# Transformer layer: attention, product-key expert lookup, gated mixing, output projection

A Trainium2 kernel in Tile, and a series of changes to it. Each change is traced through the code, then its result is given.

A `Stream` of steps drives the weight work: each step's `prep` loads weights and splits them into high and low parts, and its `mm` issues the matmuls into PSUM banks. A `Background` object runs generators between steps, so softmax, top-k, gate and list work is traced among the matmuls. In the expert phase `gate_gen` builds gates in `GB`, `store_gen` copies them to columns 256 to 511 of `AG` in DRAM, `UStep` writes activations to columns 0 to 255, and `lists_gen` sorts the 16384 experts into `listD` and `listI`. Each `VStep` gathers rows of `AG` and `expert_v` through `listI` and accumulates into eight banks, with a conditional block for the blocks that the fixed schedule skips. The framework derives every semaphore from the tile accesses in traced order and gives a tile its slot at its first write.

## The inputs

The reference program's inputs, by name, type and shape:

~~~text
x: float32 [1, 256, 2048]
p: float32 [1, 1, 256, 256]
positions: int32 [1, 256]
mix_norm_gain: float32 [1, 2048]
w_in: float32 [1, 2048, 2112]
w_pool: float32 [1, 4, 256, 256]
pool_scale: float32 [1, 1024]
q_lat_gain: float32 [1, 512]
kv_lat_gain: float32 [1, 512]
w_uq: float32 [1, 512, 1536]
w_ukv: float32 [1, 512, 2048]
q_norm_gain: float32 [1, 192]
k_norm_gain: float32 [1, 192]
w_out: float32 [1, 2048, 2048]
ffn_norm_gain: float32 [1, 2048]
w_pq: float32 [1, 2048, 2048]
sub_k1: float32 [1, 8, 128, 128]
sub_k2: float32 [1, 8, 128, 128]
expert_u: float32 [1, 16384, 2048]
expert_v: float32 [1, 16384, 2048]
ple_norm_gain: float32 [1, 2048]
w_ple_gate: float32 [1, 2048, 2048]
w_ple_proj: float32 [1, 256, 2048]
norm_g_2: float32 [1, 2048]
w_in_2: float32 [1, 2048, 11264]
q_norm_g_2: float32 [1, 128]
k_norm_g_2: float32 [1, 128]
sgu_norm_g_2: float32 [1, 128]
w_spatial_2: float32 [1, 8, 128, 128]
b_spatial_2: float32 [1, 8, 128]
w_proj_a_2: float32 [1, 1024, 2048]
w_proj_b_2: float32 [1, 1024, 2048]
w_out_2: float32 [1, 2048, 2048]
~~~

## The kernel

This version passes the check below. Parts that the changes do not touch are left out, as marked.

~~~python
import math
from itertools import islice
from contextlib import ExitStack
import numpy as np
import concourse.bass as bass
import concourse.tile as tile
from concourse import mybir
from concourse._compat import with_exitstack
from concourse.masks import make_identity
F32 = mybir.dt.float32
F32R = mybir.dt.float32r
BF16 = mybir.dt.bfloat16
I32 = mybir.dt.int32
U32 = mybir.dt.uint32
AF = mybir.ActivationFunctionType
OP = mybir.AluOpType
AX = mybir.AxisListType.X
EPS = 1e-6
GC1 = math.sqrt(2.0 / math.pi)
GC3 = GC1 * 0.044715
NEG = -3.0e38
NE = 128
WB = 4
NF = 8
NFU = 64
WA, WB0, WB1 = 82, 27, 111
class Background:
    def __init__(self):
        self.gens, self.credit = [], 0.0
    def add(self, g):
        self.gens.append(g)
    def one(self):
        if not self.gens:
            return 0.0
        try:
            c = next(self.gens[0])
            return 1.0 if c is None else c
        except StopIteration:
            self.gens.pop(0)
            return 0.0
    def run(self, budget):
        self.credit = min(self.credit, 0.0) + budget
        while self.credit > 0 and self.gens:
            self.credit -= self.one()
    def drain(self):
        while self.gens:
            self.one()
        self.credit = 0.0
class Stream:
    def __init__(self):
        self.steps, self.ip, self.im = [], 0, 0
    def prep(self):
        while self.ip < len(self.steps) and self.ip <= self.im + self.steps[self.ip].la:
            if sum(s.nw for s in self.steps[self.im:self.ip + 1]) > WB:
                break
            self.steps[self.ip].prep()
            self.ip += 1
    def adv(self, n, bg=None, budget=1.0):
        for _ in range(n):
            self.prep()
            self.steps[self.im].mm()
            self.im += 1
            if bg is not None:
                bg.run(budget)
# ... lines 65 to 71 left out
def tile_kernel(ctx: ExitStack, tc: tile.TileContext, A, out, dbg=None):
    nc = tc.nc
    V, S, T, G, SP = nc.vector, nc.scalar, nc.tensor, nc.gpsimd, nc.sync
    PS = bass.MemoryType.PSUM
    dbg = dbg or {}
    const = ctx.enter_context(tc.tile_pool(name="const", bufs=1))
    wp = ctx.enter_context(tc.tile_pool(name="wp", bufs=1))
    xp = ctx.enter_context(tc.tile_pool(name="xp", bufs=1))
    psp = ctx.enter_context(tc.tile_pool(name="psp", bufs=4, space=PS))
    ctx.enter_context(tc.manual_schedule())
    def raw_tile():
        return wp.tile([128, 2048], F32, tag="raw", name="raw", bufs=3)
    def wh_tile():
        return wp.tile([128, 1024], F32R, tag="wh", name="wh", bufs=WB)
    def wl_tile():
        return wp.tile([128, 1024], F32R, tag="wl", name="wl", bufs=WB)
    def bank(tag):
        return psp.tile([128, 512], F32, tag=tag, name=tag)
    def dump(name, ap):
        if name in dbg:
            SP.dma_start(dbg[name], ap)
    def split(hi, lo, src):
        S.activation(hi, src, AF.Copy)
        V.tensor_tensor(lo, src, hi.bitcast(F32), op=OP.subtract)
# ... lines 96 to 100 left out
    def rms_gen(y, ssq, n, inv):
        m = const.tile([128, 16], F32, tag="rs_m", name="rs_m", bufs=2)[:, :n]
        ti = const.tile([128, 16], I32, tag="rs_i", name="rs_i", bufs=2)[:, :n]
        b = const.tile([128, 16], F32, tag="rs_b", name="rs_b", bufs=2)[:, :n]
# ... lines 105 to 113 left out
    h = const.tile([128, 2, 2048], F32, name="h")
    ident = const.tile([128, 128], F32, name="ident")
    make_identity(nc, ident)
    gc = const.tile([128, 92], F32, name="gc")
    gst = const.tile([16, 128], F32, name="gst")
    def load_x(c0, c1):
        SP.dma_start(h[:, :, c0:c1], A["x"][0, :, c0:c1].rearrange("(b p) c -> p b c", p=128))
    load_x(0, 256)
    S.dma_start(gst, A["mix_norm_gain"][0].rearrange("(k p) -> k p", p=128))
    warm = const.tile([128, 1], F32, name="warm")
# ... lines 124 to 128 left out
    g2t = const.tile([76, 128], F32, name="gst2")
# ... lines 130 to 153 left out
    def gains_gen():
        pt = bank("ms")
        T.transpose(pt[:, :76], g2t, ident[:76, :76])
        S.activation(gc[:, 16:92], pt[:, :76], AF.Copy)
        yield 0.3
    def gcol(name, k=0):
        return gc[:, cols[name] + k:cols[name] + k + 1]
    def bcast(ap, n):
        return bass.AP(tensor=ap.tensor, offset=ap.offset, ap=[[0, 128], [1, n]])
    junk = const.tile([128, 512], BF16, name="junk")
    strm = Stream()
    bg = Background()
    class GStep:
        def __init__(self, g, k):
            self.g, self.k = g, k
            self.la = 3
            self.nw = 2 if g.ncols > 1024 else 1
        def prep(self):
            g, k = self.g, self.k
            if k % g.kper == 0:
                n = min(g.kper, g.nk - k)
                raw = raw_tile()[:, :n * g.ncols].rearrange("p (k c) -> p k c", k=n)
                if g.blocked:
                    r0 = k // 8 * 1024
                    src = g.W[r0:r0 + 1024].rearrange("(q b i) c -> q i b c", q=4, b=8)
                    for q in range(4):
                        SP.dma_start(raw[32 * q:32 * q + 32],
                                     src[q][:, k % 8:k % 8 + n, g.col0:g.col0 + g.ncols])
                else:
                    src = g.W[(g.k0 + k) * 128:(g.k0 + k + n) * 128, g.col0:g.col0 + g.ncols]
                    SP.dma_start(raw, src.rearrange("(k p) c -> p k c", p=128))
                g.raw = raw
            raw = g.raw[:, k % g.kper, :]
            self.w = []
            cut = g.chunks[0][1] if self.nw == 2 else g.ncols
            for b0, b1 in ((0, cut), (cut, g.ncols))[:self.nw]:
                hi, lo = wh_tile()[:, :b1 - b0], wl_tile()[:, :b1 - b0]
                split(hi, lo, raw[:, b0:b1])
                self.w += [(hi[:, c0 - b0:c0 - b0 + sz], lo[:, c0 - b0:c0 - b0 + sz]) for c0, sz in g.chunks
                           if b0 <= c0 < b1]
        def mm(self):
            g, k = self.g, self.k
            if k == 0:
                g.acc = [[bank(g.tags[c]) for c in range(len(g.chunks))] for tb in range(2)]
            first, last = k == 0, k == g.nk - 1
            for tb in range(2):
                xh, xl = g.lhs(k, tb)
                for c, (c0, sz) in enumerate(g.chunks):
                    hi, lo = self.w[c]
                    o = g.acc[tb][c][:, :sz]
                    T.matmul(o, xh, hi, start=first, stop=False)
                    T.matmul(o, xh, lo, start=False, stop=False)
                    T.matmul(o, xl, hi, start=False, stop=last)
            if last:
                for tb in range(2):
                    for c, (c0, sz) in enumerate(g.chunks):
                        g.evac(tb, c0, sz, g.acc[tb][c][:, :sz])
                if g.after:
                    g.after()
    class Group:
        pass
    C1024 = [(0, 512), (512, 512)]
    def gemm(W, nk, col0, chunks, lhs, evac, k0=0, kper=2, tags=("acc", "acc", "ms"), after=None, blocked=False):
        g = Group()
        g.W, g.nk, g.col0, g.chunks, g.lhs, g.evac, g.k0, g.kper, g.tags, g.after, g.blocked = (
            W, nk, col0, chunks, lhs, evac, k0, kper, tags, after, blocked)
        g.ncols = sum(s for _, s in chunks)
        for k in range(nk):
            strm.steps.append(GStep(g, k))
    xt = {}
    def new_xt():
        xt["h"] = xp.tile([128, 16, 256], F32R, tag="xh", name="xh")
        xt["l"] = xp.tile([128, 16, 256], F32R, tag="xl", name="xl")
    def lhs_pair(hi, lo):
        return lambda k, tb: (hi()[:, k, tb * 128:(tb + 1) * 128], lo()[:, k, tb * 128:(tb + 1) * 128])
    lhs_x = lhs_pair(lambda: xt["h"], lambda: xt["l"])
    home = {}
    def transposed(src, col, hi, lo, j, n=2, blocked=False):
        pt = bank("ms")
        if blocked:
            g = home["gath"].tile([128, n, 2, 128], F32, tag="gath", name="gath", bufs=1)
# ... lines 235 to 246 left out
    def xt_gen(gname, j0, j1):
        for j in range(j0, j1):
            transposed(h, lambda k: gcol(gname, k), xt["h"], xt["l"], j, blocked=gname == "ffn")
            yield
    def flat(t):
        return t.rearrange("p a b -> p (a b)")
    def small(name, n):
        return const.tile([128, n], F32, name=name)
    ssp = {n: const.tile([128, 2, 4], F32, name=f"ss_{n}") for n in ("mix", "ffn", "ple", "n2")}
    rr = {n: small(f"r_{n}", 2) for n in ("mix", "ffn", "ple", "n2")}
    def square_part(name, tb, c0):
        S.activation(junk, h[:, tb, c0:c0 + 512], AF.Square, accum_out=ssp[name][:, tb, c0 // 512:c0 // 512 + 1])
    def finish_gen(name):
        ss = const.tile([128, 2], F32, tag="ss2", name="ss2", bufs=2)
        V.tensor_reduce(ss, ssp[name], AX, OP.add)
        yield from rms_gen(rr[name], ss, 2, 1.0 / 2048)
# ... lines 263 to 271 left out
    def nothing():
        pass
    p1 = ExitStack()
    mx = p1.enter_context(tc.tile_pool(name="mx", bufs=1))
    home["gath"] = mx
    def m8(shape, dt=F32, name="m8"):
        return mx.tile(shape, dt, tag="m8", name=name, bufs=7)
    lat = m8([128, 2, 1024], name="lat")
    krope = mx.tile([128, 2, 64], F32, name="krope")
    xpool = m8([128, 2, 1024], name="xpool")
    band = m8([128, 4, 384], name="band")
    r_lat = mx.tile([128, 4], F32, name="r_lat")
    L = {}
    tabs = {n: mx.tile([128, 2, 64], F32, name=n) for n in ("qc", "qs", "kc", "ks")}
# ... lines 286 to 291 left out
    def ev_pool(tb, c0, sz, ps):
        S.activation(xpool[:, tb, c0:c0 + sz], ps, AF.Copy, scale=rr["mix"][:, tb:tb + 1])
    def ev_q(i):
        def f(tb, c0, sz, ps):
            S.activation(L["q"][tb].rearrange("p h d -> p (h d)")[:, 768 * i + c0:768 * i + c0 + sz], ps, AF.Copy,
                         scale=r_lat[:, tb:tb + 1])
        return f
    def ev_kv(base):
        def f(tb, c0, sz, ps):
            S.activation(L["kv"][:, tb].rearrange("p h d -> p (h d)")[:, base + c0:base + c0 + sz], ps, AF.Copy,
                         scale=r_lat[:, 2 + tb:3 + tb])
        return f
    def ev_h(base, ss=None):
        def f(tb, c0, sz, ps):
            d = h[:, tb, base + c0:base + c0 + sz]
# ... lines 307 to 311 left out
    C512 = [(0, 512)]
    def ev_pool_at(base):
        return lambda tb, c0, sz, ps: ev_pool(tb, base + c0, sz, ps)
    gemm(A["w_in"][0], 16, 0, C512, lhs_x, ev_pool_at(0), kper=4)
# ... lines 316 to 346 left out
    X = {}
    def setup_pool():
        rg = mx.tile([128, 2, 64], F32, name="rg")
        G.dma_start(rg[:, 0], bcast(A["q_norm_gain"][0, 128:192], 64))
        G.dma_start(rg[:, 1], bcast(A["k_norm_gain"][0, 128:192], 64))
        posi = mx.tile([128, 2], I32, name="posi")
        G.dma_start(posi, A["positions"][0].rearrange("(b p) -> p b", p=128))
        inv = mx.tile([128, 32], F32, name="inv")
# ... lines 355 to 368 left out
    def trig_gen():
        posf = mx.tile([128, 2], F32, name="posf")
        V.tensor_copy(posf, X["posi"])
        ang = mx.tile([128, 2, 32], F32, name="ang")
# ... lines 373 to 375 left out
        MAGIC = 12582912.0
# ... lines 377 to 379 left out
        trig = mx.tile([128, 2, 2, 32], F32, name="trig")
        kk = mx.tile([128, 2, 32], F32, name="kk")
# ... lines 382 to 425 left out
    ssl = mx.tile([128, 6], F32, name="ssl")
# ... lines 427 to 448 left out
    L["kv"] = mx.tile([128, 2, 8, 256], F32, name="kv")
    def pool_gen():
        dT = xp.tile([128, 8, 256], F32, tag="xh", name="dT")
        wpool = L["wpool"]
        yp = xp.tile([128, 2, 8, 256], F32R, tag="xl", name="yp")
# ... lines 454 to 474 left out
    qkr = {n: mx.tile([128, 4, 256], F32, name=n) for n in ("qTr", "kTr")}
    rqk = {n: mx.tile([128, 2, 8], F32, name=n) for n in ("rq", "rk")}
    ssh = mx.tile([128, 2, 8], F32, name="ssh")
    sqp = mx.tile([128, 8, 64], F32, name="sqp")
    def sumsq(src, n):
        for tb in range(2):
            for hd in range(8):
                S.activation(junk[:, :n], src[tb][:, hd, 0:n], AF.Square, accum_out=ssh[:, tb, hd:hd + 1])
                if hd % 2:
                    yield 0.7
    def rotate(dst, x, ct, st, tmp):
        n = x.shape[1]
        cb = ct[:, None, :].to_broadcast([128, n, 64])
# ... lines 488 to 491 left out
        V.tensor_tensor(dst[:, :, 32:64], dst[:, :, 32:64], tmp[:, :, 0:32], op=OP.add)
    def nope_T(dst, src, colname, hd):
        pt = bank("ms")
        for i in range(2):
            for tb in range(2):
                T.transpose(pt[:, i * 256 + tb * 128:i * 256 + (tb + 1) * 128], src[tb][:, hd + i, 0:128], ident)
        S.activation(dst[:, hd:hd + 2, :].rearrange("p a b -> p (a b)"), pt, AF.Copy, scale=gcol(colname))
    def rope_T(dst, rot, j):
        pt = bank("ms")
        for i in range(2):
# ... lines 502 to 524 left out
    krot = mx.tile([128, 2, 64], F32, name="krot")
# ... lines 526 to 551 left out
    mask1 = mx.tile([128, 256], F32, name="mask1")
    G.memset(mask1, 0.0)
    G.memset(mask1[0:64, 192:256], -1e30)
    def softmax(pool, s, ps, rcol, mask, n):
        V.scalar_tensor_tensor(s[:, :n], ps, rcol, mask[:, 256 - n:256], op0=OP.mult, op1=OP.add)
        nm = pool.tile([128, 2], F32, tag="nm", name="nm", bufs=6)
        V.tensor_reduce(nm[:, 0:1], s[:, :n], AX, OP.max, negate=True)
        return nm
    def softmax2(s, nm, n):
        S.activation(s[:, :n], s[:, :n], AF.Exp, bias=nm[:, 0:1], accum_out=nm[:, 1:2])
        V.reciprocal(nm[:, 1:2], nm[:, 1:2])
        S.activation(s[:, :n], s[:, :n], AF.Copy, scale=nm[:, 1:2])
    def probs_T(pool, s0, s1):
# ... lines 565 to 568 left out
        pT = pool.tile([128, 384], F32, tag="pT", name="pT", bufs=2)
# ... lines 570 to 572 left out
    def att_gen():
        rq, kv = rqk["rq"], L["kv"]
        sv, nv, pv = {}, {}, {}
        def scores(hd):
# ... lines 577 to 584 left out
            sv[hd] = [mx.tile([128, 256], F32, tag=f"s{tb}", name=f"s{tb}", bufs=3) for tb in range(2)]
            nv[hd] = [softmax(mx, sv[hd][tb], ps[:, tb * 256:tb * 256 + 128 * (tb + 1)], rq[:, tb, hd:hd + 1], mask1,
                              128 * (tb + 1)) for tb in range(2)]
        def exps(hd):
            for tb in range(2):
                softmax2(sv[hd][tb], nv[hd][tb], 128 * (tb + 1))
        def probs(hd):
            pv[hd] = probs_T(mx, *sv[hd])
# ... lines 593 to 616 left out
    for k in range(8):
        while odone[0] <= k:
            bg.one()
        strm.adv(1, bg, 1.5)
    bg.drain()
    dump("oth", ot["h"].bitcast(F32))
    strm.adv(2)
# ... lines 624 to 626 left out
    strm.adv(6, bg, 1.1)
    bg.drain()
    bg.add(xt_gen("ffn", 4, 8))
    bg.add(squares_gen("ffn", nothing))
    p1.close()
    dump("h1", h)
    dr = ctx.enter_context(tc.tile_pool(name="dr", bufs=1, space=bass.MemoryType.DRAM))
    hD = dr.tile([128, 2, 2048], F32, name="hD")
    G.dma_start(hD, h)
    if "stop1" in dbg:
        bg.drain()
        return
    p2 = ExitStack()
    tk = p2.enter_context(tc.tile_pool(name="tk", bufs=1))
    home["gath"] = tk
    big = p2.enter_context(tc.tile_pool(name="big", bufs=1))
    GB = big.tile([128, NE, 64], F32, name="GB")
    pq2 = [h[:, :, 1024 * i:1024 * i + 1024] for i in range(2)]
    skT = GB[:, 64:96, :].rearrange("p a b -> p (a b)").rearrange("p (s n) -> p s n", s=16)
    AG = dr.tile([NE * 128, 512], F32, name="AG")
    listD = dr.tile([NE * 128, 64], F32, name="listD")
    xf = big.tile([128, NF, 256], F32, name="xf")
    def t1(dt, name):
        return tk.tile([128, 256], dt, tag="t1", name=name, bufs=5)
    def g2(shape, dt=F32, name="g2"):
        return tk.tile(shape, dt, tag="g2", name=name, bufs=5)
    iota = tk.tile([128, 16], F32, name="iota")
    G.iota(iota, pattern=[[1, 16]], base=0, channel_multiplier=0, allow_small_or_imprecise_dtypes=True)
    r_bc = tk.tile([128, 256], F32, name="r_bc")
    iotaf = tk.tile([128, 128], F32, name="iotaf")
    G.iota(iotaf, pattern=[[1, 128]], base=0, channel_multiplier=0, allow_small_or_imprecise_dtypes=True)
    eT = tk.tile([128, 2, 256], F32, name="eT")
    gT = tk.tile([128, 256], F32, name="gT")
    vsel2 = [tk.tile([128, 8, 16], F32, name=f"vsel{s}") for s in range(2)]
    i122 = [[tk.tile([128, 8, 16], F32, name=f"i{s}{b}") for s in range(2)] for b in range(2)]
    csel2 = [tk.tile([128, 8, 16], U32, name=f"csel{s}") for s in range(2)]
    esel = [tk.tile([128, 128], F32, name=f"e{s}") for s in range(2)]
    gsel = tk.tile([128, 128], F32, name="gsel")
    pcol = tk.tile([128, 1], F32, name="pcol")
    G.iota(pcol, pattern=[[0, 1]], base=0, channel_multiplier=1, allow_small_or_imprecise_dtypes=True)
    idf = tk.tile([128, 192], F32, name="idf")
    G.iota(idf, pattern=[[128, 192]], base=0, channel_multiplier=1, allow_small_or_imprecise_dtypes=True)
    posU = tk.tile([128, 128], U32, name="posU")
    listI = tk.tile([128, 128], U32, name="listI")
    flag = tk.tile([1, 4], F32, name="flag")
    flagI = tk.tile([1, 1], I32, name="flagI")
    gap = tk.tile([1, 1], F32, name="gap")
    ubank = [bank("acc") for _ in range(3)]
    cnt = bank("acc")
    PP = {}
    steps = {}
    class UStep:
        def __init__(self, f):
            self.f = f
            self.nf = NF if f < NFU else 0
            self.nw = 1 if self.nf == 8 else 2
            self.la = 1
            self.uT = None
            steps[f] = self
        def load(self):
            e = self.f * 128
            raw = raw_tile().rearrange("p (g c) -> p g c", g=4)
            src = A["expert_u"][0, e:e + 128, :].rearrange("(g j) (s q c) -> s q j g c", g=4, s=2, q=4)
            for i in range(8):
                s, q = i // 4, i % 4
                SP.dma_start(raw[32 * q:32 * q + 32, :, 256 * s:256 * s + 256], src[s, q])
            self.raw = raw
        def turn(self):
            self.load()
            uT = big.tile([128, 16, 4, 32], F32, tag="uT", name="uT", bufs=2)
            V.transpose(uT.rearrange("p b g j -> p g b j"), self.raw.rearrange("p g (b i) -> p g b i", i=32))
            self.uT = uT.rearrange("p b g j -> p (b g j)")
        def prep(self):
            if self.uT is None:
                self.turn()
            n = (16 - self.nf) * 128 // self.nw
            self.u = []
            for i in range(self.nw):
                hi, lo = wh_tile()[:, :n], wl_tile()[:, :n]
                S.activation(hi, self.uT[:, self.nf * 128 + i * n:self.nf * 128 + (i + 1) * n], AF.Copy)
                self.u.append((hi, lo))
            if self.f + 1 < NE:
                steps[self.f + 1].turn()
            for i, (hi, lo) in enumerate(self.u):
                V.tensor_tensor(lo, self.uT[:, self.nf * 128 + i * n:self.nf * 128 + (i + 1) * n], hi.bitcast(F32),
                                op=OP.subtract)
        def mm(self):
            acc = ubank[self.f % 3][:, 0:256]
            for k in range(self.nf):
                T.matmul(acc, self.uT[:, k * 128:(k + 1) * 128], xf[:, k, :], start=(k == 0), stop=False)
            per = (16 - self.nf) // self.nw
            for k in range(self.nf, 16):
                hi, lo = self.u[(k - self.nf) // per]
                c = slice((k - self.nf) % per * 128, ((k - self.nf) % per + 1) * 128)
                T.matmul(acc, hi[:, c], xt["h"][:, k, :], start=(k == 0), stop=False)
                T.matmul(acc, hi[:, c], xt["l"][:, k, :], start=False, stop=False)
                T.matmul(acc, lo[:, c], xt["h"][:, k, :], start=False, stop=(k == 15))
            u_finish()
            a = t1(F32, "ga")
            S.activation(a, acc, AF.Square)
            V.scalar_tensor_tensor(a, a, GC1 / GC3, acc, op0=OP.add, op1=OP.mult)
            pend.append((self.f, acc, a))
    pend = []
    def u_finish():
        if not pend:
            return
        f, x, a = pend.pop()
        S.activation(a, a, AF.Tanh, scale=GC3)
        V.scalar_tensor_tensor(a, a, 1.0, x, op0=OP.add, op1=OP.mult)
        G.dma_start(AG[f * 128:f * 128 + 128, 0:256], a)
    class VStep:
        la = 1
        nw = 2
        acc = None
        def __init__(self, b, tbs, first, last, rest=None):
            self.b, self.tbs, self.first, self.last, self.rest = b, tbs, first, last, rest
        @staticmethod
        def tiles():
            ag = tk.tile([128, 512], F32, tag="o1", name="ag", bufs=3)
            return ag, raw_tile()[:, 0:2048], t1(F32R, "ph"), t1(F32R, "pl")
        def prep(self):
            idx = bass.IndirectOffsetOnAxis(ap=listI[:, self.b:self.b + 1], axis=0)
            if self.rest:
                ag, raw, ph, pl = self.rest
            else:
                ag, raw, ph, pl = self.tiles()
            G.indirect_dma_start(out=ag, out_offset=None, in_=AG[:, :], in_offset=idx)
            G.indirect_dma_start(out=raw, out_offset=None, in_=A["expert_v"][0], in_offset=idx)
            c = slice(128 * self.tbs[0], 128 * self.tbs[-1] + 128)
            V.tensor_tensor(ag[:, c], ag[:, c], ag[:, 256 + c.start:256 + c.stop], op=OP.mult)
            split(ph[:, c], pl[:, c], ag[:, c])
            self.p = (ph, pl)
            self.w = []
            for c in range(2):
                if self.rest:
                    hi, lo = [xt[n].rearrange("p k t -> p (k t)")[:, c * 1024:(c + 1) * 1024] for n in "hl"]
                else:
                    hi, lo = wh_tile()[:, :1024], wl_tile()[:, :1024]
                split(hi, lo, raw[:, c * 1024:(c + 1) * 1024])
                self.w += [(hi[:, i * 512:(i + 1) * 512], lo[:, i * 512:(i + 1) * 512]) for i in range(2)]
        def mm(self):
            if VStep.acc is None:
                VStep.acc = [[bank("acc" if tb == 0 else "ms") for c in range(4)] for tb in range(2)]
            ph, pl = self.p
            for tb in self.tbs:
                t = slice(tb * 128, (tb + 1) * 128)
                first, last = tb in self.first, tb in self.last
                for c in range(4):
                    o = VStep.acc[tb][c]
                    T.matmul(o, ph[:, t], self.w[c][0], start=first, stop=False)
                    T.matmul(o, ph[:, t], self.w[c][1], start=False, stop=False)
                    T.matmul(o, pl[:, t], self.w[c][0], start=False, stop=last)
    def v_order():
        both = list(range(WB0, WA))
        one = [x for ab in zip(range(WB0), range(WA, WA + WB0)) for x in ab] + list(range(WA + WB0, WB1))
        out, nb, no = [], 0, 0
        while nb < len(both) or no < len(one):
            if no >= len(one) or nb * len(one) <= no * len(both) and nb < len(both):
                out.append((both[nb], (0, 1)))
                nb += 1
            else:
                out.append((one[no], (0,) if one[no] < WA else (1,)))
                no += 1
        i = max(i for i, (b, tbs) in enumerate(out) if len(tbs) == 2)
        return out[:i] + out[i + 1:] + [out[i]]
    for f in range(NE):
        strm.steps.append(UStep(f))
    def sk_gen():
        sk = raw_tile().rearrange("p (a b) -> p a b", a=16)
        S.dma_start(sk[:, 0:8], A["sub_k1"][0].rearrange("h n d -> n h d"))
        S.dma_start(sk[:, 8:16], A["sub_k2"][0].rearrange("h n d -> n h d"))
        yield
        pt = bank("ms")
        for tb in range(2):
            T.transpose(pt[:, tb * 128:(tb + 1) * 128], rr["ffn"][:, tb:tb + 1].to_broadcast([128, 128]), ident)
        V.tensor_copy(r_bc, pt[:, 0:256])
        yield
        yield
        yield
        for j in range(4):
            pt = bank("ms")
            for i in range(4):
                T.transpose(pt[:, i * 128:(i + 1) * 128], sk[:, 4 * j + i, :], ident)
            S.activation(skT[:, 4 * j:4 * j + 4, :].rearrange("p a b -> p (a b)"), pt, AF.Copy)
            yield
    def p_gen():
        pin = g2([128, 2, 256], name="pin")
        S.dma_start(pin, A["p"][0, 0].rearrange("(b p) c -> p b c", p=128))
        PP["h"] = g2([128, 2, 256], F32R, "pph")
        PP["l"] = g2([128, 2, 256], F32R, "ppl")
        yield 3.0
        pt = bank("ms")
        for kk in range(2):
            for tb in range(2):
                T.transpose(pt[:, kk * 256 + tb * 128:kk * 256 + (tb + 1) * 128],
                            pin[:, tb, kk * 128:(kk + 1) * 128], ident)
        split(flat(PP["h"]), flat(PP["l"]), pt)
        yield
    def scores_gen(grp):
        for h2 in range(2):
# ... lines 827 to 839 left out
            for tb in range(2):
                ps = bank("ms")
                for i in range(2):
                    for side in range(2):
                        T.matmul(ps[:, (2 * i + side) * 128:(2 * i + side + 1) * 128],
                                 qT[i][:, side, tb * 128:(tb + 1) * 128],
                                 skT[:, side * 8 + 4 * grp + 2 * h2 + i, :], start=True, stop=True)
                S.activation(pq2[grp][:, tb, h2 * 512:h2 * 512 + 512], ps, AF.Copy)
                yield 0.5
    def pairs_gen(tb, grp):
        for h2 in range(2):
            s = pq2[grp][:, tb, h2 * 512:h2 * 512 + 512].rearrange("p (a b) -> p a b", a=4)
            yield from topk_pair(tb, 4 * grp + 2 * h2, s)
    def top16(vals, idx, src, n):
        tmp = g2([128, 256], name="mr")[:, :n]
        V.max(vals[:, 0:8], src)
        V.max_index(idx[:, 0:8], vals[:, 0:8], src)
        V.match_replace(tmp, vals[:, 0:8], src, NEG)
        V.max(vals[:, 8:16], tmp)
        V.max_index(idx[:, 8:16], vals[:, 8:16], tmp)
    def topk_pair(tb, h0, s):
        vsel, i12, csel = vsel2[tb], i122[tb], csel2[tb]
        for i in range(2):
            hd = h0 + i
            v12 = tk.tile([128, 2, 16], F32, tag="v12", name="v12", bufs=2)
            ix = tk.tile([128, 2, 16], U32, tag="ix", name="ix", bufs=2)
            for side in range(2):
                top16(v12[:, side], ix[:, side], s[:, 2 * i + side, :], 128)
                V.tensor_copy(i12[side][:, hd, :], ix[:, side])
                yield 1.05
            cand = g2([128, 16, 16], name="cand")
            V.tensor_tensor(cand, v12[:, 0][:, :, None].to_broadcast([128, 16, 16]),
                            v12[:, 1][:, None, :].to_broadcast([128, 16, 16]), op=OP.add)
            top16(vsel[:, hd], csel[:, hd], cand.rearrange("p a b -> p (a b)"), 256)
            yield 2.1
    def topk_gen(tb):
        vsel, i12, csel = vsel2[tb], i122[tb], csel2[tb]
        ci = csel.rearrange("p a b -> p (a b)")
        rc = tk.tile([128, 128], U32, tag="rc", name="rc", bufs=1)
        rf = tk.tile([128, 8, 16], F32, tag="rf", name="rf", bufs=1)
        for side in range(2):
            if side == 0:
                V.tensor_scalar(rc, ci, 4, None, op0=OP.logical_shift_right)
            else:
# ... lines 884 to 896 left out
        sm = tk.tile([128, 8], F32, tag="sm", name="sm", bufs=2)
# ... lines 898 to 912 left out
    def gate_gen(t0, cost):
        def one_hots(b):
            o1 = tk.tile([128, 4, 128], F32, tag="o1", name="o1", bufs=3)
            o2 = tk.tile([128, 4, 128], F32, tag="o2", name="o2", bufs=3)
            for j in range(4):
                t = 4 * b + j
                S.activation(o2[:, j], iotaf, AF.Square, bias=eT[:, 1, t:t + 1])
                V.tensor_scalar(o1[:, j], iotaf, eT[:, 0, t:t + 1], gT[:, t:t + 1], op0=OP.is_equal, op1=OP.mult)
            S.activation(flat(o2), flat(o2), AF.Relu, scale=-1.0, bias=1.0)
            return o1, o2
        def products(b, oh):
            acc = bank("ms")
            o1, o2 = oh
            for j in range(4):
                T.matmul(acc[:, j * 128:(j + 1) * 128], o2[:, j], o1[:, j], start=True, stop=True)
            for j in range(4):
                t = (4 * b + j) % 128
                T.matmul(cnt[:, 128 * tb:128 * tb + 128], o2[:, j].bitcast(BF16)[:, 1::2], o1[:, j].bitcast(BF16)[:, 1::2],
                         start=(t == 0), stop=(t == 127))
            return acc
        def place(b, acc):
            S.activation(GB[:, :, 4 * b:4 * b + 4], acc.rearrange("p (t f) -> p f t", t=4), AF.Copy)
        tb, b0 = t0 // 128, t0 // 4
        ohs = []
        for i in range(2):
            ohs.append(one_hots(b0 + i))
            yield cost
        for b in range(16):
            acc = products(b0 + b, ohs.pop(0))
            if b < 14:
                ohs.append(one_hots(b0 + b + 2))
            yield cost
            place(b, acc)
    def store_gen(t0, cost):
        dst = AG.rearrange("(f e) c -> e f c", e=128)
        for i in range(16):
            G.dma_start(dst[:, 8 * i:8 * i + 8, 256 + t0:320 + t0], GB[:, 8 * i:8 * i + 8, :])
            yield cost
    def lists_gen():
        wt = g2([128, 1024], BF16, "wt")
        V.memset(wt[:, 0:384], 0.0)
        V.memset(wt[:, 512:896], 1.0)
        V.tensor_scalar(wt[:, 384:512], iotaf, pcol, None, op0=OP.is_gt)
        ab = t1(BF16, "ab")
        V.tensor_scalar(ab, cnt[:, 0:256], 0.0, None, op0=OP.is_gt)
        a, b = ab[:, 0:128], ab[:, 128:256]
        cls = g2([128, 4, 128], BF16, "cls")
        V.tensor_tensor(cls[:, 1], a, b, op=OP.mult)
        V.tensor_tensor(cls[:, 0], a, cls[:, 1], op=OP.subtract)
        V.tensor_tensor(cls[:, 2], b, cls[:, 1], op=OP.subtract)
        V.tensor_tensor(cls[:, 3], a, cls[:, 2], op=OP.add)
        V.tensor_scalar(cls[:, 3], cls[:, 3], -1.0, 1.0, op0=OP.mult, op1=OP.add)
        pt = bank("ms")
        for c in range(4):
            T.matmul(pt[:, c:c + 1], cls[:, c], wt[:, 512:513], start=True, stop=True)
        tot = t1(BF16, "tot")
        V.tensor_copy(tot[:, 0:4], pt[:, 0:4])
        ps = bank("ms")
        T.matmul(ps, wt[:, 384:512], cls.rearrange("p a b -> p (a b)"), start=True, stop=False)
        for c in range(4):
            T.matmul(ps, tot[:, c:c + 1].to_broadcast([128, 128]), wt[:, 384 - 128 * c:896 - 128 * c],
                     start=False, stop=(c == 3))
        q = g2([128, 4, 128], name="q")
        V.tensor_tensor(q, cls, ps.rearrange("p (a b) -> p a b", a=4), op=OP.mult)
        pf = t1(F32, "pf")
        V.tensor_reduce(pf[:, 0:128], q.rearrange("p a b -> p b a"), AX, OP.add)
        V.tensor_copy(posU, pf[:, 0:128])
        V.tensor_scalar(flag[:, 0:1], ps[0:1, 128:129], float(WB0 * 128), None, op0=OP.is_lt)
        V.tensor_scalar(flag[:, 1:2], ps[0:1, 256:257], float(WA * 128), None, op0=OP.is_gt)
        V.tensor_scalar(flag[:, 2:3], ps[0:1, 384:385], float(WB1 * 128), None, op0=OP.is_gt)
        V.tensor_tensor(flag[:, 0:1], flag[:, 0:1], flag[:, 1:2], op=OP.add)
        V.tensor_tensor(flagI, flag[:, 0:1], flag[:, 2:3], op=OP.add)
        yield 3.0
        for f in range(NE):
            i = G.indirect_dma_start(out=listD[:, :], out_offset=bass.IndirectOffsetOnAxis(ap=posU[:, f:f + 1], axis=0),
                                     in_=idf[:, f:f + 64], in_offset=None)
            tc.declare_no_dep(i.ins, group="list", reason="the rows written are all different")
            tc.add_to_no_dep_group("list", i.ins)
            G.memset(gap, 0.0)
            if f % 5 == 4:
                yield 2.0
        lt = t1(F32, "lt")
        G.dma_start(GB, listD.rearrange("(b p) o -> b p o", p=128))
        for _ in range(4):
            yield 2.0
        V.tensor_copy(lt[:, 0:128], GB[:, :, 0])
        pt = bank("ms")
        T.transpose(pt[:, 0:128], lt[:, 0:128], ident)
        V.tensor_copy(listI, pt[:, 0:128])
        yield
    def both_gen(a, b, na, nb):
        a, b = iter(a), iter(b)
        live = True
        while live:
            live = False
            for it, n in ((a, na), (b, nb)):
                for _ in range(n):
                    c = next(it, None)
                    if c is not None:
                        live = True
                        yield c
    def chain(*gens):
        for g in gens:
            yield from g
    def peer_gen():
        yield from chain(pairs_gen(0, 0), scores_gen(1), pairs_gen(0, 1), topk_gen(0))
        rest = chain(pairs_gen(1, 0), pairs_gen(1, 1), topk_gen(1))
        yield from gate_gen(0, 1.2)
        yield from both_gen(store_gen(0, 0.1), islice(rest, 14), 1, 1)
        yield from gate_gen(64, 1.2)
        yield from both_gen(store_gen(64, 0.1), rest, 1, 2)
        yield from gate_gen(128, 1.2)
        yield from store_gen(128, 0.6)
        yield from gate_gen(192, 1.2)
        yield from both_gen(store_gen(192, 0.2), lists_gen(), 1, 1)
        yield from p_gen()
    def xs_gen():
        def scaled(k):
            x[k] = xf[:, k, :] if k < NF else t1(F32, "xs")
            V.tensor_tensor(x[k], xt["h"][:, k, :].bitcast(F32), xt["l"][:, k, :].bitcast(F32), op=OP.add)
            V.tensor_tensor(x[k], x[k], r_bc, op=OP.mult)
        def parts(k):
            split(xt["h"][:, k, :], xt["l"][:, k, :], x.pop(k))
        x = {}
        yield from pipelined((scaled, parts), 16, 1.0)
    strm.adv(2)
    for _ in range(4):
        bg.one()
        strm.adv(1)
    bg.drain()
    bg.add(sk_gen())
    xs = Background()
    xs.add(xs_gen())
    for k in range(6, 16):
# ... lines 1047 to 1051 left out
        strm.adv(1)
    bg.drain()
    bg.add(scores_gen(0))
    for k in range(8):
        xs.one()
        strm.adv(1, bg, 0.7)
    bg.drain()
    bg.add(peer_gen())
    strm.adv(8, bg, 1.3)
    strm.adv(NFU, bg, 2.2)
    strm.adv(NE - NFU, bg, 2.0)
    u_finish()
    bg.drain()
    pp = GB[:, 0:64, :].rearrange("p a b -> p (a b)").rearrange("p (b c) -> p b c", b=2)
    def ev_pp(base):
        def f(tb, c0, sz, ps):
            S.activation(pp[:, tb, base + c0:base + c0 + sz], ps, AF.Copy, scale=0.5)
        return f
    lhs_pp = lhs_pair(lambda: PP["h"], lambda: PP["l"])
    gemm(A["w_ple_proj"][0], 2, 0, C1024, lhs_pp, ev_pp(0), tags=("ms", "ms"))
    vs = v_order()
    seen = [[i for i, (b, tbs) in enumerate(vs) if tb in tbs] for tb in range(2)]
    for i, (b, tbs) in enumerate(vs):
        strm.steps.append(VStep(b, tbs, [tb for tb in range(2) if seen[tb][0] == i],
                                [tb for tb in range(2) if seen[tb][-1] == i]))
    NV = len(vs)
    gemm(A["w_ple_proj"][0], 2, 1024, C1024, lhs_pp, ev_pp(1024))
    def ev_gate(base):
        def f(tb, c0, sz, ps):
            t = g2([128, 512], name="gt")
            S.activation(t, ps, AF.Tanh, scale=rhalf[:, tb:tb + 1])
            c = base + c0
            gated.append((t, pp[:, tb, c:c + sz], h[:, tb, c:c + sz]))
            pending["n2"].append((tb, c))
        return f
    gated = []
    def add_gated():
        for t, proj, d in gated:
            V.scalar_tensor_tensor(t, t, 1.0, proj, op0=OP.add, op1=OP.mult)
            V.tensor_tensor(d, d, t, op=OP.add)
        gated.clear()
    rhalf = small("rhalf", 2)
    for i in range(2):
        gemm(A["w_ple_gate"][0], 16, 1024 * i, C1024, lhs_x, ev_gate(1024 * i), after=add_gated)
    r2 = rr["n2"]
    def t8(dt=F32):
        return b8.tile([128, 2048], dt, tag="b8", name="b8", bufs=9)
    B = {}
    def nat(n):
        return B[n].rearrange("p (b c) -> p b c", b=2)
    def get(n, tb):
        return B[n].rearrange("p (b h d) -> p b h d", b=2, d=128)[:, tb]
    def ev_plain(n):
        def f(tb, c0, sz, ps):
            if n not in B:
                B[n] = t8()
            S.activation(nat(n)[:, tb, c0:c0 + sz], ps, AF.Copy, scale=r2[:, tb:tb + 1])
        return f
    def ev_tanh(n):
        def f(tb, c0, sz, ps):
            if n not in B:
                B[n] = t8()
            S.activation(nat(n)[:, tb, c0:c0 + sz], ps, AF.Tanh, scale=r2h[:, tb:tb + 1])
        return f
    def gelu_gen(n):
        for tb in range(2):
            for c in range(2):
                x = nat(n)[:, tb, c * 512:(c + 1) * 512]
                a = b8.tile([128, 512], F32, tag="ga2", name="ga2", bufs=3)
# ... lines 1121 to 1127 left out
    def silu_gen(n):
        for tb in range(2):
            for c in range(2):
                x = nat(n)[:, tb, c * 512:(c + 1) * 512]
                a = b8.tile([128, 512], F32, tag="ga2", name="ga2", bufs=3)
# ... lines 1133 to 1135 left out
    def head_ss(n):
        for tb in range(2):
            for c in range(2):
                a = b8.tile([128, 512], F32, tag="ga2", name="ga2", bufs=3)
# ... lines 1140 to 1154 left out
    def ws_gen():
        S.dma_start(sgain, bcast(A["sgu_norm_g_2"][0], 128))
        w = b8.tile([128, 8, 128], F32, name="wsn")
# ... lines 1158 to 1170 left out
    def att2_gen():
        B["att"] = t8()
        for hd in range(8):
# ... lines 1174 to 1177 left out
            qk = b8.tile([128, 2, 256], F32, tag="qk", name="qk", bufs=2)
# ... lines 1179 to 1186 left out
            s = [b8.tile([128, 256], F32, tag=f"s{tb}", name=f"s{tb}", bufs=2) for tb in range(2)]
# ... lines 1188 to 1202 left out
    TT = {}
# ... lines 1204 to 1254 left out
        def f():
            for g in gens:
                bg.add(g())
# ... lines 1258 to 1274 left out
        def f(tb, c0, sz, ps):
            d = nat(f"ga{i}")[:, tb, c0:c0 + sz]
            V.scalar_tensor_tensor(d, d, 1.0, ps, op0=OP.add, op1=OP.mult)
# ... lines 1278 to 1285 left out
    def pair_T(n):
        return lhs_pair(lambda: TT[n + "h"].rearrange("p (k t) -> p k t", k=8),
                        lambda: TT[n + "l"].rearrange("p (k t) -> p k t", k=8))
    for i in range(2):
        gemm(A["w_proj_a_2"][0], 8, 1024 * i, C1024, pair_T("a"), ev_ya(i))
        gemm(A["w_proj_b_2"][0], 8, 1024 * i, C1024, pair_T("b"), ev_yb(i), tags=("ms", "ms"))
    def ev_out(base):
        def f(tb, c0, sz, ps):
            d = h[:, tb, base + c0:base + c0 + sz]
            V.scalar_tensor_tensor(d, ps, 0.5, d, op0=OP.mult, op1=OP.add)
            SP.dma_start(out[0, tb * 128:(tb + 1) * 128, base + c0:base + c0 + sz], d)
        return f
    for i in range(2):
        gemm(A["w_out_2"][0], 16, 1024 * i, C1024, lhs_x, ev_out(1024 * i), tags=(("acc", "ms")[i],) * 2)
    SP.dma_start(h, hD)
    strm.adv(1 + NV)
    rest = (tk.tile([128, 512], F32, tag="o1", name="ag", bufs=3),
            big.tile([128, 2048], F32, tag="uT", name="rest", bufs=2), t1(F32R, "ph"), t1(F32R, "pl"))
    with tc.If(nc.values_load(flagI[0:1, 0:1], min_val=0, max_val=3) > 0):
        for tb, blocks in ((0, list(range(WA, NE))), (1, list(range(WB0)) + list(range(WB1, NE)))):
            for b in blocks:
                v = VStep(b, (tb,), [], [], rest)
                v.prep()
                v.mm()
    strm.adv(1)
    for tb in range(2):
        for c in range(4):
            d = h[:, tb, c * 512:(c + 1) * 512]
            V.tensor_tensor(d, VStep.acc[tb][c], d, op=OP.add)
            pending["ple"].append((tb, c * 512))
    dump("h2", h)
    if "stop2" in dbg:
        return
    new_xt()
    bg.add(xt_gen("ple", 0, 8))
    bg.one()
    strm.adv(1)
    bg.one()
    strm.adv(1)
    bg.add(squares_gen("ple", lambda: V.tensor_scalar(rhalf, rr["ple"], 0.5, None, op0=OP.mult)))
    strm.adv(15, bg)
    bg.drain()
    strm.adv(1)
    bg.add(xt_gen("n2", 0, 4))
# ... lines 1330 to 1334 left out
    strm.adv(6, bg)
    bg.drain()
    strm.adv(1)
    bg.add(xt_gen("n2", 4, 8))
# ... lines 1339 to 1343 left out
    b8 = p3.enter_context(tc.tile_pool(name="b8", bufs=1))
    ss8 = b8.tile([128, 2, 8], F32, name="ss8")
    rq2 = b8.tile([128, 2, 8], F32, name="rq2")
    rk2 = b8.tile([128, 2, 8], F32, name="rk2")
    rv2 = b8.tile([128, 2, 8], F32, name="rv2")
    mask2 = b8.tile([128, 256], F32, name="mask2")
# ... lines 1350 to 1352 left out
    sgain = b8.tile([128, 128], F32, name="sgain")
    wsT = b8.tile([128, 8, 128], F32, name="wsT")
# ... lines 1355 to 1389 left out
_INS = ['x', 'p', 'positions', 'mix_norm_gain', 'w_in', 'w_pool', 'pool_scale', 'q_lat_gain', 'kv_lat_gain', 'w_uq',
# ... lines 1391 to 1393 left out
_OUT = (1, 256, 2048)
def kernel(**inputs):
# ... lines 1396 to 1399 left out
    for name in _INS:
        a = np.ascontiguousarray(inputs[name])
        arrays[f"in_{name}_dram"] = a
        aps[name] = nc.dram_tensor(f"in_{name}_dram", a.shape, mybir.dt.from_np(a.dtype), kind="ExternalInput").ap()
    out = nc.dram_tensor("out_0_dram", _OUT, F32, kind="ExternalOutput").ap()
# ... lines 1405 to 1409 left out
~~~

## The check

Each version is built for the chip and then run in the instruction-level simulator with its race detector on. The run must end, and the outputs must be finite and agree with the reference within bounds. A version can fail by a data race (a PSUM bank conflict among them), a semaphore race, a deadlock, NaN or inf, wrong values, a read of memory that it has not written, or a refusal by the build. The simulator fills memory that was never written with NaN and refuses most reads of bytes that still belong to an earlier tile. Tile gives a tile its slot at its first write; tiles of one tag take their slots in the order in which the code first writes them, while other ready work may be reordered; a deadlock over slots is found when the kernel is built.

## Change 1, to the kernel above

~~~diff
--- before.py
+++ after.py
@@ -946,7 +946,7 @@
     def store_gen(t0, cost):
         dst = AG.rearrange("(f e) c -> e f c", e=128)
         for i in range(16):
-            G.dma_start(dst[:, 8 * i:8 * i + 8, 256 + t0:320 + t0], GB[:, 8 * i:8 * i + 8, :])
+            S.dma_start(dst[:, 8 * i:8 * i + 8, 256 + t0:320 + t0], GB[:, 8 * i:8 * i + 8, :])
             yield cost
     def lists_gen():
         wt = g2([128, 1024], BF16, "wt")
~~~

The change issues the sixteen GB-to-AG copies of store_gen from the scalar engine's DMA queue instead of the GPSIMD queue. Two things are to be checked: whether each copy's read of GB stays ordered against the place() writes and the later listD load into GB, and whether the AG gathers in VStep.prep wait for the copies to land.

`place` writes `GB[:, :, 4 * b:4 * b + 4]` on the scalar engine, and each copy reads eight `f` rows, `GB[:, 8 * i:8 * i + 8, :]`. Both name one tile, so the copy carries a read-after-write on the earlier `place` calls, and the next `gate_gen` carries a write-after-read on the copies. In `both_gen(store_gen(192, 0.2), lists_gen(), 1, 1)` the sixteen copies go out in rounds 1 to 16. `lists_gen` yields once and then 25 times among its scatters, so it loads `GB` in round 27. That load is traced behind every copy and waits for its read. For its data a copy waits only on work traced before it, so the scalar queue closes no circle.

The four calls make 64 copies into columns 256 to 511 of `AG`. The `VStep` entries are appended after `bg.drain()`, so all copies are traced earlier. `AG` is a tile of `dr` and the gather reads `AG[:, :]`, so it waits on each copy's completion semaphore. The Trainium skill's page "DMA: Bandwidth & Descriptors" says that the full increment means the data has landed.

Verdict: it passes the check.

Result: the version passed the check.

## Change 2, on top of change 1

~~~diff
--- before.py
+++ after.py
@@ -22,7 +22,7 @@
 NE = 128
 WB = 4
 NF = 8
-NFU = 64
+NFU = 84
 WA, WB0, WB1 = 82, 27, 111
 class Background:
     def __init__(self):
@@ -632,7 +632,7 @@
     dump("h1", h)
     dr = ctx.enter_context(tc.tile_pool(name="dr", bufs=1, space=bass.MemoryType.DRAM))
     hD = dr.tile([128, 2, 2048], F32, name="hD")
-    G.dma_start(hD, h)
+    SP.dma_start(hD, h)
     if "stop1" in dbg:
         bg.drain()
         return
@@ -644,7 +644,7 @@
     pq2 = [h[:, :, 1024 * i:1024 * i + 1024] for i in range(2)]
     skT = GB[:, 64:96, :].rearrange("p a b -> p (a b)").rearrange("p (s n) -> p s n", s=16)
     AG = dr.tile([NE * 128, 512], F32, name="AG")
-    listD = dr.tile([NE * 128, 64], F32, name="listD")
+    listD = dr.tile([NE * 128, 1], F32, name="listD")
     xf = big.tile([128, NF, 256], F32, name="xf")
     def t1(dt, name):
         return tk.tile([128, 256], dt, tag="t1", name=name, bufs=5)
@@ -664,8 +664,8 @@
     gsel = tk.tile([128, 128], F32, name="gsel")
     pcol = tk.tile([128, 1], F32, name="pcol")
     G.iota(pcol, pattern=[[0, 1]], base=0, channel_multiplier=1, allow_small_or_imprecise_dtypes=True)
-    idf = tk.tile([128, 192], F32, name="idf")
-    G.iota(idf, pattern=[[128, 192]], base=0, channel_multiplier=1, allow_small_or_imprecise_dtypes=True)
+    idf = tk.tile([128, 128], F32, name="idf")
+    G.iota(idf, pattern=[[128, 128]], base=0, channel_multiplier=1, allow_small_or_imprecise_dtypes=True)
     posU = tk.tile([128, 128], U32, name="posU")
     listI = tk.tile([128, 128], U32, name="listI")
     flag = tk.tile([1, 4], F32, name="flag")
@@ -738,22 +738,21 @@
         la = 1
         nw = 2
         acc = None
-        def __init__(self, b, tbs, first, last, rest=None):
+        def __init__(self, b, tbs, first, last, rest=False):
             self.b, self.tbs, self.first, self.last, self.rest = b, tbs, first, last, rest
-        @staticmethod
-        def tiles():
-            ag = tk.tile([128, 512], F32, tag="o1", name="ag", bufs=3)
-            return ag, raw_tile()[:, 0:2048], t1(F32R, "ph"), t1(F32R, "pl")
         def prep(self):
             idx = bass.IndirectOffsetOnAxis(ap=listI[:, self.b:self.b + 1], axis=0)
+            ag = tk.tile([128, 512], F32, tag="o1", name="ag", bufs=3)
+            G.indirect_dma_start(out=ag, out_offset=None, in_=AG[:, :], in_offset=idx)
             if self.rest:
-                ag, raw, ph, pl = self.rest
+                raw = big.tile([128, 2048], F32, tag="uT", name="rest", bufs=2)
             else:
-                ag, raw, ph, pl = self.tiles()
-            G.indirect_dma_start(out=ag, out_offset=None, in_=AG[:, :], in_offset=idx)
+                raw = raw_tile()[:, 0:2048]
             G.indirect_dma_start(out=raw, out_offset=None, in_=A["expert_v"][0], in_offset=idx)
             c = slice(128 * self.tbs[0], 128 * self.tbs[-1] + 128)
             V.tensor_tensor(ag[:, c], ag[:, c], ag[:, 256 + c.start:256 + c.stop], op=OP.mult)
+            ph = t1(F32R, "ph")
+            pl = t1(F32R, "pl")
             split(ph[:, c], pl[:, c], ag[:, c])
             self.p = (ph, pl)
             self.w = []
@@ -787,8 +786,7 @@
             else:
                 out.append((one[no], (0,) if one[no] < WA else (1,)))
                 no += 1
-        i = max(i for i, (b, tbs) in enumerate(out) if len(tbs) == 2)
-        return out[:i] + out[i + 1:] + [out[i]]
+        return out
     for f in range(NE):
         strm.steps.append(UStep(f))
     def sk_gen():
@@ -865,7 +863,7 @@
             ix = tk.tile([128, 2, 16], U32, tag="ix", name="ix", bufs=2)
             for side in range(2):
                 top16(v12[:, side], ix[:, side], s[:, 2 * i + side, :], 128)
-                V.tensor_copy(i12[side][:, hd, :], ix[:, side])
+                S.activation(i12[side][:, hd, :], ix[:, side], AF.Copy)
                 yield 1.05
             cand = g2([128, 16, 16], name="cand")
             V.tensor_tensor(cand, v12[:, 0][:, :, None].to_broadcast([128, 16, 16]),
@@ -985,17 +983,15 @@
         yield 3.0
         for f in range(NE):
             i = G.indirect_dma_start(out=listD[:, :], out_offset=bass.IndirectOffsetOnAxis(ap=posU[:, f:f + 1], axis=0),
-                                     in_=idf[:, f:f + 64], in_offset=None)
+                                     in_=idf[:, f:f + 1], in_offset=None)
             tc.declare_no_dep(i.ins, group="list", reason="the rows written are all different")
             tc.add_to_no_dep_group("list", i.ins)
             G.memset(gap, 0.0)
-            if f % 5 == 4:
-                yield 2.0
+            if f % 6 == 5:
+                yield 1.0
         lt = t1(F32, "lt")
-        G.dma_start(GB, listD.rearrange("(b p) o -> b p o", p=128))
-        for _ in range(4):
-            yield 2.0
-        V.tensor_copy(lt[:, 0:128], GB[:, :, 0])
+        SP.dma_start(lt[:, 0:128], listD.rearrange("(b p) o -> b (p o)", p=128))
+        yield
         pt = bank("ms")
         T.transpose(pt[:, 0:128], lt[:, 0:128], ident)
         V.tensor_copy(listI, pt[:, 0:128])
@@ -1024,7 +1020,7 @@
         yield from gate_gen(128, 1.2)
         yield from store_gen(128, 0.6)
         yield from gate_gen(192, 1.2)
-        yield from both_gen(store_gen(192, 0.2), lists_gen(), 1, 1)
+        yield from both_gen(store_gen(192, 0.1), lists_gen(), 1, 2)
         yield from p_gen()
     def xs_gen():
         def scaled(k):
@@ -1057,7 +1053,7 @@
         strm.adv(1, bg, 0.7)
     bg.drain()
     bg.add(peer_gen())
-    strm.adv(8, bg, 1.3)
+    strm.adv(8, bg, 2.0)
     strm.adv(NFU, bg, 2.2)
     strm.adv(NE - NFU, bg, 2.0)
     u_finish()
@@ -1299,15 +1295,12 @@
         gemm(A["w_out_2"][0], 16, 1024 * i, C1024, lhs_x, ev_out(1024 * i), tags=(("acc", "ms")[i],) * 2)
     SP.dma_start(h, hD)
     strm.adv(1 + NV)
-    rest = (tk.tile([128, 512], F32, tag="o1", name="ag", bufs=3),
-            big.tile([128, 2048], F32, tag="uT", name="rest", bufs=2), t1(F32R, "ph"), t1(F32R, "pl"))
     with tc.If(nc.values_load(flagI[0:1, 0:1], min_val=0, max_val=3) > 0):
         for tb, blocks in ((0, list(range(WA, NE))), (1, list(range(WB0)) + list(range(WB1, NE)))):
             for b in blocks:
-                v = VStep(b, (tb,), [], [], rest)
+                v = VStep(b, (tb,), [], [tb], True)
                 v.prep()
                 v.mm()
-    strm.adv(1)
     for tb in range(2):
         for c in range(4):
             d = h[:, tb, c * 512:(c + 1) * 512]
@@ -1316,6 +1309,7 @@
     dump("h2", h)
     if "stop2" in dbg:
         return
+    strm.adv(1)
     new_xt()
     bg.add(xt_gen("ple", 0, 8))
     bg.one()
~~~

The change raises NFU, narrows listD to one word per row, retimes background work, allocates the conditional VStep tiles inside prep, drops v_order's final reordering and moves one strm.adv(1) below the h update. Two things are to be checked: whether every VStep in vs has accumulated into VStep.acc before h reads it, and whether tiles first written inside tc.If get free slots.

`v_order` gives 55 two-sided and 56 one-sided entries, so `NV` is 111, and two `GStep` entries of `w_ple_proj` stand in front of them. `strm.adv(1 + NV)` runs 112 steps: two `GStep` and 110 `VStep`. The last entry, block 110 with `tbs` (1,), runs its `mm` in the moved `strm.adv(1)`, below the loop that adds `VStep.acc` to `h`. Its products are lost there, but that is a fault at run time, and the build comes first.

That entry is already prepared: `la` is 1 and two entries weigh 2 + 2 = `WB`. Its `ph` and `pl` hold two of the five `t1` slots until its matmuls read them.

The conditional body runs 46 + 44 = 90 `VStep` objects, each now taking two new `t1` tiles, so it uses all five slots. It is scheduled as one unit and cannot start with three free. The freeing matmuls write `VStep.acc[1]`, which the `h` loop must read first, and that loop must follow the body's writes. The block waits for the matmuls and they wait for the block.

Verdict: it deadlocks.

Result: the version deadlocked.

~~~text
DeadlockException: Deadlock detected!
Tile ph_18060 (needed by I-18050, BassTileConditionalBlock from kernel.py::1298) is waiting for a slot of tag 't1' of pool 'tk' (bufs=5); only 2 of that tag's slots are held (by ph_18000, pl_18001), but this control-flow block can't start until as many are free as its body uses.
If the tiles on a line above must be live at the same time, raise bufs= for their tag or give some of them another tag.
  line 1399, in kernel: with tile.TileContext(nc) as tc:
~~~

## Change 3, to the kernel above

~~~diff
--- before.py
+++ after.py
@@ -632,7 +632,7 @@
     dump("h1", h)
     dr = ctx.enter_context(tc.tile_pool(name="dr", bufs=1, space=bass.MemoryType.DRAM))
     hD = dr.tile([128, 2, 2048], F32, name="hD")
-    G.dma_start(hD, h)
+    SP.dma_start(hD, h)
     if "stop1" in dbg:
         bg.drain()
         return
~~~

The change issues the copy of h into hD from the sync engine's DMA queue instead of the GPSIMD queue. Two things are to be checked: whether the copy finishes reading h before scores_gen overwrites it through pq2, and whether the copy can wait on the sync queue for the final h without blocking loads on which that h depends.

`pq2` is two views of `h`, and `scores_gen` writes them with `S.activation(pq2[grp][:, tb, h2 * 512:h2 * 512 + 512], ps, AF.Copy)`. `SP.dma_start(hD, h)` is traced before `bg.add(scores_gen(0))`. Both name the tile `h`, so the activation carries a write-after-read on the copy and waits for its completion semaphore, whichever queue issued it. The later `SP.dma_start(h, hD)` carries a read-after-write on `hD`. The Trainium skill's page "DMA: Bandwidth & Descriptors" says that sharing a queue does not order two DMAs, and here the semaphore does.

`Stream.adv` calls `self.prep()` before `mm()`, so a weight load enters the sync queue before the matmuls that use it and before the evacuation that writes `h`. The copy depends only on writes traced before it, and their loads stand in front of it. Those loads take `raw` slots, three in all, freed by work also traced before, mostly splits in earlier `prep` calls. Loads behind the copy are delayed, but nothing that the copy waits for needs them, so the wait ends.

Verdict: it passes the check.

Result: the version passed the check.

## Change 4, to the kernel above

~~~diff
--- before.py
+++ after.py
@@ -985,7 +985,7 @@
         yield 3.0
         for f in range(NE):
             i = G.indirect_dma_start(out=listD[:, :], out_offset=bass.IndirectOffsetOnAxis(ap=posU[:, f:f + 1], axis=0),
-                                     in_=idf[:, f:f + 64], in_offset=None)
+                                     in_=idf[:, f:f + 1], in_offset=None)
             tc.declare_no_dep(i.ins, group="list", reason="the rows written are all different")
             tc.add_to_no_dep_group("list", i.ins)
             G.memset(gap, 0.0)
~~~

The change makes each indirect scatter in lists_gen send one column of idf instead of 64, while listD keeps 64 columns. Two things are to be checked: whether each scatter with a one-word source still lands at column 0 of the listD row named by posU, and whether every listD word that the load into GB reads has been written.

`out=listD[:, :]` has rows of 64 words, and the offset acts on `axis=0`, so `posU` picks a row at a pitch that `listD` sets, not the source. `idf[:, f:f + 1]` gives each partition one word, the expert number 128 × `f` plus the partition, and it goes to column 0 of that row. `cls` puts each expert in exactly one of four classes and `ps` adds exclusive counts, so 128 scatters of 128 words reach 16384 different rows. The first place holds.

`listD` is `[NE * 128, 64]`. Each scatter now fills one word of a row and leaves columns 1 to 63 as the allocation left them. `G.dma_start(GB, listD.rearrange("(b p) o -> b p o", p=128))` then reads all 64 columns of every row, so 63 of every 64 words it reads were never written, and the simulator holds NaN there.

No value computed from the list uses those words, since `V.tensor_copy(lt[:, 0:128], GB[:, :, 0])` takes only the written column. The rule on unwritten memory alone is broken, at the read of `listD`.

Verdict: it produces NaN or inf.

Result: the version produced NaN or inf.

~~~text
NonfiniteError: listD_2661 has 1032192 nan elements, 98.4375%
~~~

## Change 5, on top of change 3

~~~diff
--- before.py
+++ after.py
@@ -22,7 +22,7 @@
 NE = 128
 WB = 4
 NF = 8
-NFU = 64
+NFU = 84
 WA, WB0, WB1 = 82, 27, 111
 class Background:
     def __init__(self):
@@ -644,7 +644,7 @@
     pq2 = [h[:, :, 1024 * i:1024 * i + 1024] for i in range(2)]
     skT = GB[:, 64:96, :].rearrange("p a b -> p (a b)").rearrange("p (s n) -> p s n", s=16)
     AG = dr.tile([NE * 128, 512], F32, name="AG")
-    listD = dr.tile([NE * 128, 64], F32, name="listD")
+    listD = dr.tile([NE * 128, 1], F32, name="listD")
     xf = big.tile([128, NF, 256], F32, name="xf")
     def t1(dt, name):
         return tk.tile([128, 256], dt, tag="t1", name=name, bufs=5)
@@ -664,8 +664,8 @@
     gsel = tk.tile([128, 128], F32, name="gsel")
     pcol = tk.tile([128, 1], F32, name="pcol")
     G.iota(pcol, pattern=[[0, 1]], base=0, channel_multiplier=1, allow_small_or_imprecise_dtypes=True)
-    idf = tk.tile([128, 192], F32, name="idf")
-    G.iota(idf, pattern=[[128, 192]], base=0, channel_multiplier=1, allow_small_or_imprecise_dtypes=True)
+    idf = tk.tile([128, 128], F32, name="idf")
+    G.iota(idf, pattern=[[128, 128]], base=0, channel_multiplier=1, allow_small_or_imprecise_dtypes=True)
     posU = tk.tile([128, 128], U32, name="posU")
     listI = tk.tile([128, 128], U32, name="listI")
     flag = tk.tile([1, 4], F32, name="flag")
@@ -865,7 +865,7 @@
             ix = tk.tile([128, 2, 16], U32, tag="ix", name="ix", bufs=2)
             for side in range(2):
                 top16(v12[:, side], ix[:, side], s[:, 2 * i + side, :], 128)
-                V.tensor_copy(i12[side][:, hd, :], ix[:, side])
+                S.activation(i12[side][:, hd, :], ix[:, side], AF.Copy)
                 yield 1.05
             cand = g2([128, 16, 16], name="cand")
             V.tensor_tensor(cand, v12[:, 0][:, :, None].to_broadcast([128, 16, 16]),
@@ -985,17 +985,15 @@
         yield 3.0
         for f in range(NE):
             i = G.indirect_dma_start(out=listD[:, :], out_offset=bass.IndirectOffsetOnAxis(ap=posU[:, f:f + 1], axis=0),
-                                     in_=idf[:, f:f + 64], in_offset=None)
+                                     in_=idf[:, f:f + 1], in_offset=None)
             tc.declare_no_dep(i.ins, group="list", reason="the rows written are all different")
             tc.add_to_no_dep_group("list", i.ins)
             G.memset(gap, 0.0)
-            if f % 5 == 4:
-                yield 2.0
+            if f % 6 == 5:
+                yield 1.0
         lt = t1(F32, "lt")
-        G.dma_start(GB, listD.rearrange("(b p) o -> b p o", p=128))
-        for _ in range(4):
-            yield 2.0
-        V.tensor_copy(lt[:, 0:128], GB[:, :, 0])
+        SP.dma_start(lt[:, 0:128], listD.rearrange("(b p) o -> b (p o)", p=128))
+        yield
         pt = bank("ms")
         T.transpose(pt[:, 0:128], lt[:, 0:128], ident)
         V.tensor_copy(listI, pt[:, 0:128])
@@ -1024,7 +1022,7 @@
         yield from gate_gen(128, 1.2)
         yield from store_gen(128, 0.6)
         yield from gate_gen(192, 1.2)
-        yield from both_gen(store_gen(192, 0.2), lists_gen(), 1, 1)
+        yield from both_gen(store_gen(192, 0.1), lists_gen(), 1, 2)
         yield from p_gen()
     def xs_gen():
         def scaled(k):
@@ -1057,7 +1055,7 @@
         strm.adv(1, bg, 0.7)
     bg.drain()
     bg.add(peer_gen())
-    strm.adv(8, bg, 1.3)
+    strm.adv(8, bg, 2.0)
     strm.adv(NFU, bg, 2.2)
     strm.adv(NE - NFU, bg, 2.0)
     u_finish()
~~~

The change raises NFU to 84, makes listD one word wide, loads it straight into lt from the sync queue, moves an index copy to the scalar engine and retimes background work. Two things are to be checked: whether all 128 single-word scatters land in listD before lt reads it, and whether lt's t1 slot and sync-queue wait leave UStep free to proceed.

The group "list" removes dependencies among the 128 scatters. `SP.dma_start(lt[:, 0:128], ...)` is not put in it, so it waits on every scatter. They write 128 × 128 = 16384 words to different rows, which is all of the one-word-wide `listD`.

`lt` takes one of five `t1` slots and gives it back after `T.transpose`. Its load waits on scatters that read only `posU` and `idf`, both traced earlier. `UStep` loads behind it on the sync queue are delayed, and no scatter needs them.

A third place decides whether `listI` is written. `both_gen` stops after a round in which every `next` gives None, and the `yield` behind the `lt` load is bare. `lists_gen` first gives 1 + 21 = 22 costs, the last at `f` = 125. Call 23 issues the load and gives None; call 24 transposes and writes `listI`. With two calls a round, both fall in round 12, where `store_gen` still yields 0.1 for its twelfth copy. `listI` is complete before `VStep.prep` uses it, and the last four copies read `GB` with its gates intact. The raised budget gives 8 × 2.0 = 16.0 over the eight steps against the 16.8 that `pairs_gen(0, 0)` costs, so `scores_gen(1)` still starts after the last of them.

Verdict: it passes the check.

Result: the version passed the check.

## Change 6, to the kernel above

~~~diff
--- before.py
+++ after.py
@@ -1024,7 +1024,7 @@
         yield from gate_gen(128, 1.2)
         yield from store_gen(128, 0.6)
         yield from gate_gen(192, 1.2)
-        yield from both_gen(store_gen(192, 0.2), lists_gen(), 1, 1)
+        yield from both_gen(store_gen(192, 0.1), lists_gen(), 1, 2)
         yield from p_gen()
     def xs_gen():
         def scaled(k):
@@ -1057,7 +1057,7 @@
         strm.adv(1, bg, 0.7)
     bg.drain()
     bg.add(peer_gen())
-    strm.adv(8, bg, 1.3)
+    strm.adv(8, bg, 2.0)
     strm.adv(NFU, bg, 2.2)
     strm.adv(NE - NFU, bg, 2.0)
     u_finish()
~~~

The change advances lists_gen two yields per store_gen(192) yield, lowers that store's cost, and raises the background budget over the eight steps before the UStep run. Two things are to be checked: whether all sixteen store_gen(192) copies are issued before lists_gen loads listD into GB, and whether scores_gen(1) starts only after the query values it reads have been produced.

`both_gen(store_gen(192, 0.1), lists_gen(), 1, 2)` takes one store step and then two list steps a round. `lists_gen` yields 3.0 once and 2.0 at `f % 5 == 4`, 25 times, so its call 27 issues the last scatters and the load of `listD` into `GB`. Call 27 falls in round 14, after the store has issued `i` = 0 to 13. Copies 14 and 15 are traced behind that load and wait for it, so `f` rows 112 to 127 of `GB` hold list words in place of gates.

A list word is 128 × (`f` + column) + partition from `idf`, which reaches 24447. It goes to `AG` columns 448 to 511, and `VStep.prep` multiplies it into `ag` for tokens 192 to 255. Every access is ordered, so no race shows; the sums are simply far too large.

`pairs_gen(0, 0)` yields twelve times at a total cost of 16.8, against 8 × 2.0. The eighth budget takes the twelfth yield and leaves the credit at -0.8, so `scores_gen(1)` starts after all eight steps' `mm`. That place holds.

Verdict: it gives wrong values.

Result: the version gave wrong values.

~~~text
output 0 (1, 256, 2048): relative error 1.325e+03 (under 2e-2 is asked for); farthest at (0, 253, 1161): -6186715.5 for -572.1512451171875
~~~
